# A change to a kernel

A Trainium2 kernel in raw Bass. Each change is traced through the code before it is run; then its result is given, and at the end why.

## The inputs

From the reference program:

~~~python
D_MODEL = 1024
BATCH = 1
SEQ = 1024
DEPTH = 1
CTX_LEN = 256
GRID_W = 64
ROPE_BASE = 10000.0
NORM_EPS = 1e-6
DA_HEADS = 4
DA_QK_DIM = 64
DA_V_DIM = 2 * DA_QK_DIM
DA_WIDTH = DA_HEADS * DA_V_DIM
Q_BLOCK = 128
GLA_HEADS = 4
GLA_K_DIM = 64
GLA_V_DIM = 128
GLA_WIDTH = GLA_HEADS * GLA_V_DIM
GLA_GATE_RANK = 16
GLA_GATE_TAU = 16.0
GLA_CHUNK = 64
MIX_WIDTH = DA_WIDTH + GLA_WIDTH
IN_PROJ_SIZES = (DA_HEADS * 2 * DA_QK_DIM, DA_HEADS * 2 * DA_QK_DIM, DA_WIDTH,
                 GLA_HEADS * GLA_K_DIM, GLA_HEADS * GLA_K_DIM, GLA_WIDTH, GLA_WIDTH,
                 GLA_GATE_RANK, GLA_GATE_RANK)
IN_PROJ_DIM = sum(IN_PROJ_SIZES)
N_GROUPS = 4
EXPERTS_PER_GROUP = 8
N_EXPERTS = N_GROUPS * EXPERTS_PER_GROUP
TOP_K = 2
EXPERT_HIDDEN = 512
DISPATCH_BLOCK = 128
D_RNN = 1024
RNN_BLOCKS = 8
RNN_BLOCK_W = D_RNN // RNN_BLOCKS
CONV_W = 4
LRU_C = 8.0
N_HEADS = 8
QK_NOPE = 128
QK_ROPE = 64
QK_DIM = QK_NOPE + QK_ROPE
V_DIM = 128
Q_LORA = 256
KV_LORA = 256
def setup_inputs(seed=0):
    out = dict(first_inputs(seed))
    for name, value in second_inputs(seed + 1).items():
        if name != "x":
            out[name + "_2"] = value
    return out
def setup_inputs(seed=0):
    import zlib
    import numpy as np
    out = dict(_drawn_inputs(seed))
    spreads = {}
    factors = {'norm_mix_g': 3.309,
     'norm_ffn_g': 3.288,
     'da_lambda': 6.051,
     'da_subln_g': 3.209,
     'gla_gate_b': 2.945,
     'gla_norm_g': 5.729,
     'router_group_b': 8.0,
     'router_expert_b': 4.739,
     'lru_ba_2': 46.541,
     'lru_bx_2': 33.235,
     'q_norm_g_2': 4.217,
     'qk_norm_q_g_2': 3.609,
     'qk_norm_k_g_2': 4.458,
     'router_bg_2': 13.088,
     'router_be_2': 4.722}
    for name, (base, spread) in spreads.items():
        noise = np.random.default_rng([zlib.crc32(name.encode()), seed]).standard_normal(out[name].shape)
        drawn = base * np.exp(spread * noise) if base else spread * noise
        out[name] = jnp.asarray(drawn.astype(out[name].dtype))
    for name, factor in factors.items():
        out[name] = (out[name] * factor).astype(out[name].dtype)
    return out
~~~

## The kernel

This version passes the check below. Parts that the changes do not touch are left out, as marked.

~~~python
from contextlib import ExitStack
from itertools import accumulate
import numpy as np
import concourse.bass as bass
from concourse import mybir
P = 128
F32 = mybir.dt.float32
F32R = mybir.dt.float32r
I32 = mybir.dt.int32
U32 = mybir.dt.uint32
ALU = mybir.AluOpType
ACT = mybir.ActivationFunctionType
AX_X = mybir.AxisListType.X
BANK = 512
D = 1024
KD = D // P
T = 1024
TT = T // P
# ... lines 19 to 21 left out
        self.eng, self.sem, self.n, self.base = eng, sem, 0, 0
    def mark(self, ins):
        ins.then_inc(self.sem, 1)
        self.n += 1
    def settle(self):
        self.eng.wait_ge(self.sem, self.base + self.n)
    def link(self, ins):
        self.mark(ins)
        self.settle()
# ... lines 31 to 34 left out
        self.nc, self.ctx, self.stage_sems = nc, ctx, []
        self.first, self.early = ExitStack(), ExitStack()
    def sem(self, name):
        s = self.nc.alloc_semaphore(name)
        self.stage_sems.append(s)
        return s
# ... lines 41 to 44 left out
    def keep(self, name, shape, dt=F32):
        return self.ctx.enter_context(self.nc.sbuf_tensor(name, shape, dt))
# ... lines 47 to 52 left out
    core.ident = core.keep("ident", [P, P])
    core.eps = core.keep("eps", [P, 1])
    core.ones = core.keep("ones", [P, P])
    core.chunk_incl = core.keep("chunk_incl", [P, P])
    core.chunk_suffix = core.keep("chunk_suffix", [P, P])
    core.before = core.keep("before", [P, P])
    core.causal = core.keep("causal", [P, P])
def column_rows(inp):
    rows = lambda a: a.rearrange("(n p) -> n p", p=P)
    first = [("b_ada", rows(inp["b_ada"][0])[0:2 * KD]), ("norm_mix_g", rows(inp["norm_mix_g"][0])),
             ("c", rows(inp["c"][0])), ("c_ctx", rows(inp["c_ctx"]))]
# ... lines 64 to 103 left out
    turned = core.sem("open_turned")
    half_a, half_v = core.sem("open_half_a"), core.sem("open_half_v")
# ... lines 106 to 118 left out
        sb = lambda name, shape: ctx.enter_context(nc.sbuf_tensor("open_" + name, shape, F32))
        slab = sb("slab", [P, KD, RUN])
        xt = sb("xt", [P, n, D])
        ht = sb("ht", [P, 2, KD, P])
# ... lines 123 to 125 left out
        st = sb("st", [P, n, 4])
        ps = ctx.enter_context(nc.psum_tensor("open_ps", [P, BANKS, BANK], F32))
        ps_c = ctx.enter_context(nc.psum_tensor("open_ps_c", [P, BANK], F32))
# ... lines 129 to 185 left out
                def turn_rows_of(j):
                    total = rows_at[j][1].shape[1]
                    pe.wait_ge(v_loaded[j], 16 * len(rows_at[j][0]))
                    nc.tensor.transpose(ps_v[:, j, 0:total], flat[j][0:total, :], core.ident[0:total, 0:total]) \
                        .then_inc(v_turned, 1)
# ... lines 191 to 249 left out
                def root(i):
                    act.wait_ge(squared, i + 1)
                    nc.scalar.activation(st[:, i, 1:2], st[:, i, 0:1], ACT.Sqrt, scale=1.0 / D,
                                         bias=core.eps[:]).then_inc(root_ready, 1)
# ... lines 254 to 285 left out
                def normalise(i):
                    dve.wait_ge(root_ready, i + 1)
                    ch.link(V.reciprocal(st[:, i, 2:3], st[:, i, 1:2]))
                    V.tensor_scalar(xt[:, i], xt[:, i], st[:, i, 2:3], None, ALU.mult).then_inc(xn_ready, 1)
# ... lines 290 to 347 left out
def pair(core, ctx, name, shape, side="left"):
# ... lines 349 to 351 left out
        self.parts, self.each = parts, each
# ... lines 353 to 357 left out
def keep_running(core, dst, count):
    for _ in range(count):
        core.nc.tensor.matmul(dst, core.ident[:], core.ones[:], start=True, stop=True)
# ... lines 361 to 364 left out
        last = nc.tensor.matmul(dst, a_high, b_high, start=False, stop=(k == len(terms) - 1))
# ... lines 366 to 368 left out
def linear(core, name, h, kc, tokens, w, out, features_first, n_slabs, tail=0, S=512):
# ... lines 370 to 394 left out
        ps = ctx.enter_context(nc.psum_tensor(f"{name}_ps", [P, BUF, BANK], F32))
# ... lines 396 to 566 left out
    turned, placed = core.sem("inproj_turned"), core.sem("inproj_placed")
# ... lines 568 to 573 left out
        sb = lambda n, sh: ctx.enter_context(nc.sbuf_tensor(f"inproj_{n}", sh, F32))
# ... lines 575 to 580 left out
        ps = ctx.enter_context(nc.psum_tensor("inproj_ps", [P, BUF, BANK], F32))
        ps_r = ctx.enter_context(nc.psum_tensor("inproj_ps_r", [P, BANK], F32))
        ps_t = ctx.enter_context(nc.psum_tensor("inproj_ps_t", [P, 2, BANK], F32))
# ... lines 584 to 756 left out
    core.v1, core.at1 = place_columns(core, "v1", tables[0])
    core.v2, core.at2 = place_columns(core, "v2", tables[1])
    core.mods = core.keep_early("mods", [P, 2, 2 * KD])
    core.mix_scale = core.keep_early("mix_scale", [P, 2, KD])
    core.cond = core.keep_early("cond", [P, KD, LANE])
    core.pick_wide = core.keep_early("pick_wide", [P, P])
    with ExitStack() as ctx:
        n_ctx = inp["ctx"].shape[1] // P
        hT = pair(core, ctx, "h1T", [P, KD, (n_ctx + TT) * P], side="right")
        shift = [core.mods[:, j, 0:KD] for j in range(2)]
        tiles = [(inp["ctx"][0, i * P:(i + 1) * P, :], core.mix_scale[:, 1], shift[1]) for i in range(n_ctx)]
# ... lines 768 to 774 left out
def diff_attention(core, inp, proj, qT, kT, mix, beyond_rows, early):
# ... lines 776 to 781 left out
    with ExitStack() as ctx:
        sb = lambda n, s, d=F32: ctx.enter_context(nc.sbuf_tensor("da_" + n, s, d))
# ... lines 784 to 790 left out
        small_in = core.sem("da_small_in")
# ... lines 792 to 808 left out
        G = len(GROUPS)
        assert G == 3
        TURN_LAG, WEIGH_LAG = 2, 3
        with ExitStack() as c2:
            s2 = lambda n, s, d=F32: c2.enter_context(nc.sbuf_tensor("da_" + n, s, d))
# ... lines 814 to 993 left out
def turn_normed(core, name, o, sums, g, mix):
    nc = core.nc
    H = o.shape[2]
    high, low = mix
    rooted, own = core.sem(f"{name}_rooted"), core.sem(f"{name}_dve")
    scaled, turned = core.sem(f"{name}_scaled"), core.sem(f"{name}_turned")
    high_done, low_done = core.sem(f"{name}_high_done"), core.sem(f"{name}_low_done")
    with ExitStack() as ctx:
        ps = ctx.enter_context(nc.psum_tensor(f"{name}_ps", [P, 3, BANK], F32))
# ... lines 1003 to 1051 left out
        sb = lambda n, s: ctx.enter_context(core.nc.sbuf_tensor("gla_" + n, s, F32, side="right"))
        HK = GLA_H * GLA_K
        self.inp, self.proj, self.low_rank = inp, proj, low_rank
# ... lines 1055 to 1059 left out
        self.small_in = core.sem("gla_small_in")
# ... lines 1061 to 1076 left out
def gated_linear_attention(core, inp, proj, low_rank, mod_rows, right, early, close_early):
# ... lines 1078 to 1083 left out
    with ExitStack() as ctx:
        sb = lambda n, s, d=F32: ctx.enter_context(nc.sbuf_tensor("gla_" + n, s, d))
# ... lines 1086 to 1090 left out
        g = sb("gain", [P, 1])
        gr = sb("gr", [P, TT, HV])
        x_in, small_in = early.x_in, early.small_in
# ... lines 1094 to 1123 left out
        with ExitStack() as c2:
            s2 = lambda n, s, d=F32: c2.enter_context(nc.sbuf_tensor("gla_" + n, s, d))
# ... lines 1126 to 1371 left out
        turned = core.sem("gla_turned")
# ... lines 1373 to 1380 left out
        with ExitStack() as c2:
            s2 = lambda n, s, d=F32: c2.enter_context(nc.sbuf_tensor("gla_" + n, s, d))
# ... lines 1383 to 1386 left out
            ps_c = c2.enter_context(nc.psum_tensor("gla_ps_c", [P, 2, 2, 2, P], F32))
            ps_o = c2.enter_context(nc.psum_tensor("gla_ps_o", [P, 2, 2, BANK], F32))
            ps_t = c2.enter_context(nc.psum_tensor("gla_ps_t", [P, 2, BANK], F32))
# ... lines 1390 to 1392 left out
            with nc.Block(no_gpsimd_drain=True) as block:
                @block.tensor
                def _(pe):
# ... lines 1396 to 1427 left out
                    def turn(n):
# ... lines 1429 to 1488 left out
                def _(act):
                    nc.scalar.activation(gr[:], gr[:], ACT.Silu).then_inc(silu_done, 1)
                    def root(n):
                        act.wait_ge(o_done, n + 1)
                        if n >= 1:
                            act.wait_ge(squared, n * GLA_H)
                        for h in range(GLA_H):
                            nc.scalar.activation(junk[:, h], head(n, h), ACT.Square, accum_out=st[:, n, 0, h:h + 1]).then_inc(squared, 1)
                        act.wait_ge(squared, (n + 1) * GLA_H)
                        nc.scalar.activation(st[:, n, 1], st[:, n, 0], ACT.Sqrt, scale=1.0 / GLA_V, bias=core.eps[:]) \
                            .then_inc(rooted, 1)
                    def take_high(n):
                        act.wait_ge(turned, n + 1)
# ... lines 1502 to 1519 left out
    def __init__(self, core, ctx, name, G, rt, side="left"):
        sb = lambda n, s, d=F32: ctx.enter_context(core.nc.sbuf_tensor(f"{name}_{n}", s, d, side=side))
        self.G, self.E = G, rt.E
        self.lg = sb("lg", [P, TT, G + rt.E])
# ... lines 1524 to 1526 left out
        self.first, self.beyond = sb("first", [P, rt.E]), sb("beyond", [P, rt.E])
        self.gp = sb("gp", [P, TT, 8])
# ... lines 1529 to 1549 left out
class SplitWeights:
    RB, EACH = 3, 2
    def __init__(self, core, name, w):
        self.core, self.name = core, name
# ... lines 1554 to 1558 left out
    def place_raw(self, ctx, side="left"):
        self.raw = ctx.enter_context(self.core.nc.sbuf_tensor(f"{self.name}_raw", [P, self.RB, D], F32, side=side))
    def place(self, ctx, upto, side="left"):
# ... lines 1562 to 1571 left out
        self.core.nc.scalar.copy(self.high[k // self.EACH][:, k % self.EACH], self.raw[:, k % self.RB]).then_inc(self.high_done, 1)
    def split_low(self, dve, k):
# ... lines 1574 to 1580 stand in the diff
    XB, HB = 3, 2
    x_in = [core.sem(f"{name}_x_in{b}") for b in range(XB)]
    small_in = core.sem(f"{name}_small_in")
    gain_in = core.sem(f"{name}_gain_in")
    late_in = core.sem(f"{name}_late_in")
    w_split = weights.split
    done = core.sem(f"{name}_done")
# ... lines 1588 to 1595 stand in the diff
    stored = [core.sem(f"{name}_stored{b}") for b in range(XB)]
    h_stored = [core.sem(f"{name}_h_stored{b}") for b in range(HB)]
    high, low = hT
    with ExitStack() as ctx:
        sb = lambda n, s, d=F32: ctx.enter_context(nc.sbuf_tensor(f"{name}_{n}", s, d))
        if weights.raw is None:
            weights.place_raw(ctx)
        weights.place(ctx, KD)
        raw, w_h, w_l = weights.raw, Joined(weights.high, weights.EACH), Joined(weights.low, weights.EACH)
        xt, yt, ht = sb("x", [P, XB, D]), sb("y", [P, XB, D]), sb("h", [P, HB, D])
# ... lines 1606 to 1611 stand in the diff
            gain_vector, gain = gain[0], sb("gain", [P, D])[:]
        ps = ctx.enter_context(nc.psum_tensor(f"{name}_ps", [P, 2, 2 * BANK], F32))
        ps_t = ctx.enter_context(nc.psum_tensor(f"{name}_ps_t", [P, 2 * BANK], F32))
        ps_l = ctx.enter_context(nc.psum_tensor(f"{name}_ps_l", [P, 2, BANK], F32))
        halves = [slice(h * BANK, (h + 1) * BANK) for h in range(2)]
        with nc.Block(no_gpsimd_drain=True) as block:
            @block.sync
            def _(sp):
                for k in range(weights.asked, KD):
                    weights.load(sp, k)
                for i in range(XB):
                    sp.dma_start(xt[:, i], x[i * P:(i + 1) * P, :]).then_inc(x_in[i], 16)
                for tile, row in late:
# ... lines 1625 to 1634 stand in the diff
            @block.tensor
            def _(pe):
# ... lines 1637 to 1640 left out
                def product_part(i, h, k):
                    for n, (a, b) in enumerate(terms(i, h, k)):
# ... lines 1643 to 1665 stand in the diff
                    keep_running(core, ps[:, 0, 0:P], 14)
                for k in range(KD):
                    pe.wait_ge(w_split, k + 1)
                    for i in range(2):
                        for h in range(2):
# ... lines 1671 to 1694 stand in the diff
                    weights.split_high(act, k)
                def root(i):
                    act.wait_ge(added, i + 1)
                    if i >= 1:
                        act.wait_ge(summed, i)
                    nc.scalar.activation(sq, yt[:, i % XB], ACT.Square, accum_out=st[:, i, 0:1]).then_inc(summed, 1)
                    act.wait_ge(summed, i + 1)
                    nc.scalar.activation(st[:, i, 1:2], st[:, i, 0:1], ACT.Sqrt, scale=1.0 / D, bias=core.eps[:]) \
                        .then_inc(rooted, 1)
                def keep(i):
# ... lines 1705 to 1722 stand in the diff
                for k in range(weights.ready, KD):
                    weights.split_low(dve, k)
                ch = Chain(dve, own)
                wide = lambda a: a.rearrange("p (q k) -> p q k", k=KD)
                def add_up(i):
                    b = i % XB
                    dve.wait_ge(done, i + 1)
                    dve.wait_ge(x_in[b], 16 * (i // XB + 1))
# ... lines 1731 to 1736 stand in the diff
                        y = yt[:, b]
                    V.tensor_tensor(yt[:, b], y, xt[:, b], ALU.add).then_inc(added, 1)
                def normalise(i):
                    b = i % HB
                    dve.wait_ge(rooted, i + 1)
# ... lines 1742 to 1748 stand in the diff
                    scaled = V.scalar_tensor_tensor(h, wide(yt[:, i % XB]), st[:, i, 2:3], wide(gain), ALU.mult, ALU.mult)
                    if shift is None:
                        scaled.then_inc(h_ready, 1)
# ... lines 1752 to 1769 stand in the diff
                    ch.link(V.max(q.gm[:, i], q.gp[:, i]))
                    ch.link(V.max_index(q.gi[:, i], q.gm[:, i], q.gp[:, i]))
                    ch.link(V.tensor_copy(q.gif[:, i:i + 1], q.gi[:, i, 0:1]))
                    ch.link(V.tensor_scalar(q.gsel[:, i], q.idx[:, 0:G], q.gif[:, i:i + 1], None, ALU.is_equal))
                    dve.wait_ge(logits_read, i + 1)
                    ch.link(V.tensor_tensor(q.prod[:], lg[:, i, G:GE].rearrange("p (g e) -> p g e", e=EPG),
                                            q.gsel[:, i].unsqueeze(2).broadcast_to([P, G, EPG]), ALU.mult))
                    ch.link(V.reduce_sum(q.ein[:, i], q.prod[:].rearrange("p g e -> p e g"), AX_X))
                    ch.link(V.max(q.em[:, i], q.ein[:, i]))
                    ch.link(V.max_index(q.ei[:, i], q.em[:, i], q.ein[:, i]))
                    ch.link(V.tensor_copy(q.eif[:, i], q.ei[:, i, 0:2]))
                    ch.link(V.scalar_tensor_tensor(q.eif[:, i], q.gif[:, i:i + 1].broadcast_to([P, 2]), float(EPG), q.eif[:, i],
                                                   ALU.mult, ALU.add))
                    ch.link(V.tensor_tensor(q.picks[:, i], q.idx[:, 0:q.E].unsqueeze(1).broadcast_to([P, 2, q.E]),
                                            q.eif[:, i].unsqueeze(2).broadcast_to([P, 2, q.E]), ALU.is_equal))
                    ch.link(V.tensor_tensor(q.both[:, i], q.picks[:, i, 0], q.picks[:, i, 1], ALU.add))
                    ch.link(V.tensor_tensor(q.earlier[:, i + 1], q.earlier[:, i], q.both[:, i], ALU.add))
# ... lines 1787 to 1812 stand in the diff
                choice.number(nc, rt).then_inc(numbered, 1)
                for i in range(TT):
                    b = i % XB
                    pool.wait_ge(added, i + 1)
                    pool.dma_start(out[i * P:(i + 1) * P, :], yt[:, b]).then_inc(stored[b], 16)
                    pool.wait_ge(h_ready, i + 1)
                    pool.dma_start(rows_out[i * P:(i + 1) * P, :], ht[:, i % HB]).then_inc(h_stored[i % HB], 16)
                for b in range(XB):
                    pool.wait_ge(stored[b], 16 * len(range(b, TT, XB)))
                for b in range(HB):
                    pool.wait_ge(h_stored[b], 16 * len(range(b, TT, HB)))
# ... lines 1824 to 1833 left out
        self.over = beyond_blocks(slots)
        self.steps = -(-(T - slots) // P)
# ... lines 1836 to 1843 left out
def route(core, name, choice, rt, weights):
# ... lines 1845 to 1847 left out
    G, lg = choice.G, choice.lg
# ... lines 1849 to 1854 left out
    with ExitStack() as ctx:
        sb = lambda n, s, d=F32: ctx.enter_context(nc.sbuf_tensor(f"{name}_{n}", s, d))
        idx, tok, own_row, thr = choice.idx, choice.tok, choice.own_row, choice.thr
        first, beyond = choice.first, choice.beyond
# ... lines 1859 to 1861 left out
        gx = sb("gx", [P, TT, G])
# ... lines 1863 to 1876 left out
        bcmp = sb("bcmp", [1, OVER, E])
        bef = sb("bef", [1, OVER])
        ps_r = ctx.enter_context(nc.psum_tensor(f"{name}_ps_r", [P, TT, E], F32))
        ps_c = ctx.enter_context(nc.psum_tensor(f"{name}_ps_c", [P, BANK], F32))
        ps_t = ctx.enter_context(nc.psum_tensor(f"{name}_ps_t", [P, BANK], F32))
        with nc.Block(no_gpsimd_drain=True) as block:
            @block.sync
            def _(sp):
                weights.load_first(sp)
            @block.gpsimd
# ... lines 1887 to 1889 left out
            def _(pe):
                flat = lambda a: a.rearrange("p t e -> p (t e)")
                nc.tensor.matmul(flat(ps_r[:]), core.before[:], flat(both[:]), start=True, stop=False)
# ... lines 1893 to 1898 stand in the diff
                    last = nc.tensor.matmul(ps_t[:, 0:NE], hot_s[:, n, :], hot_b[:, n, :], start=(n == 0),
# ... lines 1900 to 1908 left out
            def _(dve):
                ch = Chain(dve, own)
                V = nc.vector
                wide = lambda a, n: a.unsqueeze(2).broadcast_to([P, TT, n])
                wide2 = lambda a: a.unsqueeze(2).broadcast_to([P, TT // 2, 2 * NE])
                V.tensor_tensor(gx[:], lg[:, :, 0:G], wide(gm[:, :, 0], G), ALU.subtract).then_inc(shifted, 1)
# ... lines 1915 to 2000 left out
        last = {i % self.RAW: part for i, part in enumerate(self.order)}
# ... lines 2002 to 2046 left out
def expert_lanes(core, name, rt, xn_rows, weights, tables, F, gate, y_rows, ahead):
    nc = core.nc
    KF = F // P
# ... lines 2050 to 2053 left out
    sem = lambda n: core.sem(f"{name}_{n}")
# ... lines 2055 to 2057 left out
    gu_done, silu_done, h_ready = sem("gu_done"), sem("silu_done"), sem("h_ready")
# ... lines 2059 to 2064 left out
    over_h_ready, over_h_turned, over_hT_ready, over_y_done = (sem(f"over_{n}") for n in ("h_ready", "h_turned", "hT_ready", "y_done"))
# ... lines 2066 to 2069 left out
    with ExitStack() as ctx:
        sb = lambda n, s, d=F32: ctx.enter_context(nc.sbuf_tensor(f"{name}_{n}", s, d))
# ... lines 2072 to 2076 left out
        hT = sb("hT", [P, KF, P])
# ... lines 2078 to 2315 left out
def pairs_to_output(core, name, rt, xn_rows, weights, tables, F, y_rows, x_rows, out):
    nc = core.nc
    KF = F // P
# ... lines 2319 to 2331 left out
    h_ready = core.sem(f"{name}_h_ready")
# ... lines 2333 to 2341 left out
    over_h_ready, over_h_turned, over_hT_ready, over_y_done = (core.sem(f"{name}_over_{n}") for n in ("h_ready", "h_turned", "hT_ready", "y_done"))
# ... lines 2343 to 2349 left out
    with ExitStack() as ctx:
        sb = lambda n, s, d=F32: ctx.enter_context(nc.sbuf_tensor(f"{name}_{n}", s, d))
# ... lines 2352 to 2357 left out
        hT = sb("hT", [P, KF, P])
# ... lines 2359 to 2370 left out
        with nc.Block(no_gpsimd_drain=True) as block:
# ... lines 2372 to 2619 left out
            def _(dve):
# ... lines 2621 to 2633 left out
                def copy_h(half, par):
# ... lines 2635 to 2637 left out
                    nc.vector.tensor_copy(hT[:].rearrange("p k t -> p (k t)"), ps_h[:, 0:KF * P]).then_inc(hT_ready, 1)
# ... lines 2639 to 2644 left out
                for counter in (xT_ready[1], y_copied[1], h_ready, hT_ready):
                    dve.sem_inc(counter, 1)
# ... lines 2647 to 2667 left out
                def over_half(j):
# ... lines 2669 to 2676 left out
                    nc.vector.tensor_copy(hT[:].rearrange("p k t -> p (k t)"), ps_h[:, 0:KF * P]).then_inc(over_hT_ready, 1)
# ... lines 2678 to 2683 left out
                for i in range(TT):
                    for z, (added, rest) in enumerate(((first_added, xt[:, i]), (second_added, out_row(i)))):
# ... lines 2686 to 2688 left out
                        nc.vector.scalar_tensor_tensor(out_row(i), y_row(i, z), rt.weight[:, i, z:z + 1], rest, ALU.mult, ALU.add) \
                            .then_inc(added, 1)
def used_blocks(eng, rt):
    return eng.value_load(rt.used[0:1, 0:1], min_val=0, max_val=rt.over)
def in_groups(eng, rt, used, body):
    with eng.Fori(0, rt.over // BEYOND_EACH) as group:
# ... lines 2695 to 2697 left out
def ffn1(core, inp, mix, right, mod_rows, x1, xn, y, x3, s):
    nc = core.nc
    with ExitStack() as ctx:
        core.ctx_keep = lambda n, s, d: ctx.enter_context(nc.sbuf_tensor(n, s, d))
        rt = Routing(core, "rt1", inp["expert_w_gate"].shape[1], SLOTS1)
        router = [inp[n][0] for n in ("router_group_w", "router_expert_w", "router_group_b", "router_expert_b")]
        G = router[0].shape[1]
        F = inp["expert_w_gate"].shape[3]
        weights = [inp[n][0] for n in ("expert_w_gate", "expert_w_up", "expert_w_down")]
        with ExitStack() as c2:
            choice = Choice(core, c2, "pick1", G, rt)
            ctx_rows = ExitStack()
            ffn_rows = ctx_rows.enter_context(nc.sbuf_tensor("ffn_rows", [P, 2, D], F32))
# ... lines 2711 to 2717 stand in the diff
            ring = LaneWeights(core, c2, ctx_ahead, "exp1", rt.first_over, *weights)
            ahead = SumAhead(core, ring.lent, inp, x1, inp["w_in_2"][0][:, LATENT])
            route(core, "route1", choice, rt, ring)
            expert_lanes(core, "exp1", rt, xn, ring, weights, F, core.gate_rows[:, 1], y, ahead)
        with ExitStack() as c2:
            uT = pair(core, c2, "u1T", [P, KD, T])
            combine_norms(core, inp, rt, y, x1, core.gate_rows, x3, uT, ahead, s["c_rows"])
# ... lines 2725 to 2729 left out
class SumAhead:
    FIRST = 3
# ... lines 2732 to 2747 left out
def combine_norms(core, inp, rt, y_rows, x, r, out, uT, ahead, c_rows):
    nc = core.nc
    YB, XB, IB = 3, 3, ahead.FIRST
# ... lines 2751 to 2768 left out
    h_ready = core.sem("cn_h_ready")
    turned = core.sem("cn_turned")
    high_done = core.sem("cn_high_done")
    low_done = core.sem("cn_low_done")
    stored = [core.sem(f"cn_stored{b}") for b in range(XB)]
    high, low = uT
    with ExitStack() as ctx:
        sb = lambda n, s: ctx.enter_context(nc.sbuf_tensor(f"cn_{n}", s, F32))
# ... lines 2777 to 2779 left out
        xt, r, x3, h = ahead.xt, r, sb("x3", [P, XB, D]), sb("h", [P, 2, D])
        st = sb("st", [P, TT, 6])
        ps = ctx.enter_context(nc.psum_tensor("cn_ps", [P, 2, 2 * BANK], F32))
        ps_c = ctx.enter_context(nc.psum_tensor("cn_ps_c", [P, 2, 2, BANK], F32))
        with nc.Block(no_gpsimd_drain=True) as block:
# ... lines 2785 to 2814 left out
            def _(act):
# ... lines 2816 to 2831 left out
                def root(i, x, ready, at, summed, done):
                    act.wait_ge(ready, i + 1)
                    if i >= 2:
                        act.wait_ge(turned, i - 1)
                    nc.scalar.activation(h[:, i % 2], x, ACT.Square, accum_out=st[:, i, at:at + 1]) \
                        .then_inc(summed, 1)
                    act.wait_ge(summed, i + 1)
                    nc.scalar.activation(st[:, i, at + 1:at + 2], st[:, i, at:at + 1], ACT.Sqrt, scale=1.0 / D,
                                         bias=core.eps[:]).then_inc(done, 1)
# ... lines 2841 to 2869 left out
            def _(dve):
                ch = Chain(dve, own)
                V = nc.vector
                def add_up(i):
                    rr, w = r[:, i % 2], rt.weight
                    if i < IB:
                        dve.wait_ge(ahead.x_first, 16)
                    else:
                        dve.wait_ge(x_in[i % IB], 16 * (i // IB))
                    dve.wait_ge(y_in[i % YB], 32 * (i // YB + 1))
                    V.scalar_tensor_tensor(rr, y[i % YB][0][:], w[:, i, 0:1], xt[:, i % IB], ALU.mult, ALU.add).then_inc(first_added, 1)
                    dve.wait_ge(first_added, i + 1)
                    V.scalar_tensor_tensor(rr, y[i % YB][1][:], w[:, i, 1:2], rr, ALU.mult, ALU.add).then_inc(x2_ready, 1)
                def normalise(i):
                    dve.wait_ge(rooted, i + 1)
                    if i >= XB:
                        dve.wait_ge(stored[i % XB], 16 * (i // XB))
                    ch.link(V.reciprocal(st[:, i, 2:3], st[:, i, 1:2]))
                    V.scalar_tensor_tensor(x3[:, i % XB], r[:, i % 2], st[:, i, 2:3], g_final, ALU.mult, ALU.mult) \
                        .then_inc(x3_ready, 1)
# ... lines 2890 to 2930 left out
            def _(pe):
                def turn(i):
# ... lines 2933 to 2961 left out
def recurrent_branch(core, inp, uT, hg, gate_cols, gT):
# ... lines 2963 to 2990 left out
    with ExitStack() as ctx:
        sb = lambda n, s, d=F32: ctx.enter_context(nc.sbuf_tensor("rnn_" + n, s, d))
# ... lines 2993 to 3002 left out
        ps = ctx.enter_context(nc.psum_tensor("rnn_ps", [P, 2, 2 * BANK], F32))
# ... lines 3004 to 3007 left out
        with nc.Block(no_gpsimd_drain=True) as block:
# ... lines 3009 to 3125 left out
            def _(dve):
# ... lines 3127 to 3155 left out
                for c in range(ALL):
                    if c + 1 < ALL:
                        split_slab(c + 1)
                    if c < KD:
# ... lines 3160 to 3164 left out
                        for j in range(1, CONV):
                            ins = V.scalar_tensor_tensor(xc[:, b], xp[b][:, j:j + T], tap(j), xc[:, b], ALU.mult, ALU.add)
# ... lines 3167 to 3189 left out
def mla_front(core, inp, c_rows, qnT, knT, qrT, krT, vt, rq):
    nc = core.nc
    H, C = MLA_H, 256
    SCALE = QK ** -0.5
# ... lines 3194 to 3500 left out
def mla_attention(core, name, qnT, knT, qrT, krT, v, rq, o_pair, next_slab):
    nc = core.nc
    LAG, HELD = 4, 4
    H = MLA_H
# ... lines 3505 to 3517 left out
    with ExitStack() as ctx:
# ... lines 3519 to 3527 left out
        with nc.Block(no_gpsimd_drain=True) as block:
# ... lines 3529 to 3596 left out
            def _(act):
                def exponential(n):
# ... lines 3599 to 3604 left out
                    nc.scalar.activation(p[:, b, 0:(qt + 1) * P], ps[:, n % 2, 0:(qt + 1) * P], ACT.Exp,
                                         bias=st[:, b, 1:2], scale=rq[:, qt, h:h + 1], accum_out=ls[:, b, 0:1]) \
# ... lines 3607 to 3678 left out
def merged_product(core, name, oT, first_slab, aT, gT, mT, next_weights):
# ... lines 3680 to 3686 left out
    done = core.sem(f"{name}_done")
    ga_done, gb_done = core.sem(f"{name}_ga_done"), core.sem(f"{name}_gb_done")
    a_gated, b_gated = core.sem(f"{name}_a_gated"), core.sem(f"{name}_b_gated")
    added = core.sem(f"{name}_added")
    high_done, merged = core.sem(f"{name}_high_done"), core.sem(f"{name}_merged")
    o_h, o_l = oT
    with ExitStack() as ctx:
# ... lines 3694 to 3699 left out
        with nc.Block(no_gpsimd_drain=True) as block:
# ... lines 3701 to 3743 left out
            def _(act):
                def split(c):
                    act.wait_ge(w_in, 16 * (c + 1))
                    if c >= BUF:
                        act.wait_ge(done, c - BUF + 1)
# ... lines 3749 to 3756 left out
                for c in range(KD):
                    if c + 1 < KD:
                        gates(c + 1)
                    act.wait_ge(added, c + 1)
                    nc.scalar.copy(mT[0][:, c], a[:, c % BUF]).then_inc(high_done, 1)
# ... lines 3762 to 3773 left out
            def _(dve):
# ... lines 3775 to 3779 left out
                for c in range(KD):
                    b = c % BUF
                    dve.wait_ge(gb_done, c + 1)
                    dve.wait_ge(done, c + 1)
# ... lines 3784 to 3786 left out
                    V.tensor_tensor(a[:, b], a[:, b], gb[:, b], ALU.add).then_inc(added, 1)
                    dve.wait_ge(high_done, c + 1)
                    low_part(nc, mT[1][:, c], a[:, b], mT[0][:, c]).then_inc(merged, 1)
# ... lines 3790 to 3798 left out
def mixer2(core, inp, x3, s, x4, xn, router, new_choice, rt):
    nc = core.nc
    with ExitStack() as ctx:
# ... lines 3802 to 3814 left out
        mT = pair(core, ctx, "mergedT", [P, KD, T])
        weights = SplitWeights(core, "out2", inp["w_out_2"][0])
        weights.place_raw(ctx)
        weights.place(ctx, 2)
# ... lines 3819 to 3825 stand in the diff
    nc = core.nc
    with ExitStack() as ctx:
        core.ctx_keep = lambda n, s, d: ctx.enter_context(nc.sbuf_tensor(n, s, d))
        rt = Routing(core, "rt2", inp["exp_w1_2"].shape[1], P // 2)
        router = [inp[n][0] for n in ("router_wg_2", "router_we_2", "router_bg_2", "router_be_2")]
        G = router[0].shape[1]
        F = inp["exp_w1_2"].shape[3]
        weights = [inp[n][0] for n in ("exp_w1_2", "exp_w3_2", "exp_w2_2")]
        with ExitStack() as c2:
            choice = mixer2(core, inp, x3, s, x4, xn, router, lambda: Choice(core, c2, "pick2", G, rt, "right"), rt)
            pairs = PairWeights(core, c2, "exp2", *weights)
            route(core, "route2", choice, rt, pairs)
            pairs_to_output(core, "exp2", rt, xn, pairs, weights, F, y, x4, out)
# ... lines 3839 to 3847 left out
def program(nc, inp, out):
# ... lines 3849 to 3851 left out
    with ExitStack() as ctx:
# ... lines 3853 to 3855 left out
        mod_rows = scratch("mod_rows", (4, D))
# ... lines 3857 to 3872 left out
        x1, x3, x4 = (scratch(f"x{i}", (T, D)) for i in (1, 3, 4))
# ... lines 3874 to 3896 left out
~~~

## The check

Each version is built for the chip and then run in the instruction-level simulator with its race detector on. The run must end, and the outputs must be finite and agree with the reference within bounds. A version can fail by a data race, a semaphore race, a deadlock, NaN or inf, wrong values, a read of memory that it has not written, or a refusal by the build. The simulator fills memory that was never written with NaN and refuses most reads of bytes that still belong to an earlier tile.

## Change 1, to the kernel above

~~~diff
--- before.py
+++ after.py
@@ -1574,7 +1574,7 @@
         dve.wait_ge(self.high_done, k + 1)
         high, low = (t[k // self.EACH][:, k % self.EACH] for t in (self.high, self.low))
         low_part(self.core.nc, low, self.raw[:, k % self.RB], high).then_inc(self.split, 1)
-def residual_norm(core, name, hT, weights, x, gate, out, gain, shift, rows_out, router, choice, rt, late=()):
+def residual_norm(core, name, hT, weights, x, gate, out, gain, shift, columns, rows_out, router, choice, rt, late=()):
     nc = core.nc
     wg, we, bg, be = router
     G, GE = wg.shape[1], wg.shape[1] + we.shape[1]
@@ -1588,8 +1588,10 @@
     own = core.sem(f"{name}_dve")
     added = core.sem(f"{name}_added")
     summed, rooted = core.sem(f"{name}_summed"), core.sem(f"{name}_rooted")
-    h_ready, turned = core.sem(f"{name}_h_ready"), core.sem(f"{name}_turned")
-    half_a, half_v = core.sem(f"{name}_half_a"), core.sem(f"{name}_half_v")
+    h_ready, turned, kept = core.sem(f"{name}_h_ready"), core.sem(f"{name}_turned"), core.sem(f"{name}_kept")
+    columns_in, wr_scaled = core.sem(f"{name}_columns_in"), core.sem(f"{name}_wr_scaled")
+    shift_weighed, shift_done = core.sem(f"{name}_shift_weighed"), core.sem(f"{name}_shift_done")
+    shift_taken = core.sem(f"{name}_shift_taken")
     logits_done, logits_read = core.sem(f"{name}_logits_done"), core.sem(f"{name}_logits_read")
     numbered = core.sem(f"{name}_numbered")
     lg = choice.lg
@@ -1606,6 +1608,8 @@
         sq, turn = raw[:, 0], raw[:, 1:3].rearrange("p b (k t) -> p b k t", t=P)
         st = sb("st", [P, TT, 3])
         wr, bias = sb("wr", [P, KD, GE]), sb("bias", [P, GE])
+        wr_gain, column = sb("wr_gain", [P, KD, GE]), sb("column", [P, len(columns), KD])
+        of_shift = sb("of_shift", [P, GE])
         if isinstance(gain, bass.AP):
             gain_vector = None
         else:
@@ -1625,10 +1629,12 @@
                     sp.dma_start(tile, row.partition_broadcast(P)).then_inc(late_in, 16)
                 if gain_vector is not None:
                     sp.dma_start(gain, gain_vector.partition_broadcast(P)).then_inc(gain_in, 16)
-                sp.dma_start(wr[:, :, 0:G], wg.rearrange("(p k) n -> p k n", p=P)).then_inc(small_in, 16)
-                sp.dma_start(wr[:, :, G:GE], we.rearrange("(p k) n -> p k n", p=P)).then_inc(small_in, 16)
+                sp.dma_start(wr[:, :, 0:G], wg.rearrange("(k p) n -> p k n", p=P)).then_inc(small_in, 16)
+                sp.dma_start(wr[:, :, G:GE], we.rearrange("(k p) n -> p k n", p=P)).then_inc(small_in, 16)
                 sp.dma_start(bias[:, 0:G], bg.partition_broadcast(P)).then_inc(small_in, 16)
                 sp.dma_start(bias[:, G:GE], be.partition_broadcast(P)).then_inc(small_in, 16)
+                for c, vector in enumerate(columns):
+                    sp.dma_start(column[:, c], vector.rearrange("(k p) -> p k", p=P)).then_inc(columns_in, 16)
                 for i in range(XB, TT):
                     sp.wait_ge(added, i - XB + 1)
                     sp.dma_start(xt[:, i % XB], x[i * P:(i + 1) * P, :]).then_inc(x_in[i % XB], 16)
@@ -1643,23 +1649,25 @@
                         last = nc.tensor.matmul(ps[:, i % 2, halves[h]], a, b, start=(k == 0 and n == 0),
                                                 stop=(k == KD - 1 and n == 2))
                     return last
+                steps = [(h, k) for h in range(2) for k in range(KD)]
+                def product_steps(i, first, behind):
+                    for h, k in steps[first:behind]:
+                        last = product_part(i, h, k)
+                    if behind == len(steps):
+                        last.then_inc(done, 1)
                 def turn_rows_of(i):
-                    pe.wait_ge(h_ready, i + 1)
+                    pe.wait_ge(added, i + 1)
                     if i >= 1:
-                        pe.wait_ge(half_a, i)
-                        pe.wait_ge(half_v, i)
+                        pe.wait_ge(kept, i)
                     for k in range(KD):
-                        last = nc.tensor.transpose(ps_t[:, k * P:(k + 1) * P], ht[:, i % HB, k * P:(k + 1) * P], core.ident[:])
+                        last = nc.tensor.transpose(ps_t[:, k * P:(k + 1) * P], yt[:, i % XB, k * P:(k + 1) * P], core.ident[:])
                     last.then_inc(turned, 1)
                 def logits(i):
-                    pe.wait_ge(half_a, i + 1)
-                    pe.wait_ge(half_v, i + 1)
-                    if i == 0:
-                        pe.wait_ge(small_in, 64)
+                    pe.wait_ge(kept, i + 1)
                     if i >= 2:
                         pe.wait_ge(logits_read, i - 1)
                     for k in range(KD):
-                        last = nc.tensor.matmul(ps_l[:, i % 2, 0:GE], turn[:, i % 2, k, :], wr[:, k, :],
+                        last = nc.tensor.matmul(ps_l[:, i % 2, 0:GE], turn[:, i % 2, k, :], wr_gain[:, k, :],
                                                 start=(k == 0), stop=(k == KD - 1))
                     last.then_inc(logits_done, 1)
                 if weights.ready == 0:
@@ -1671,24 +1679,37 @@
                             last = product_part(i, h, k)
                         if k == KD - 1:
                             last.then_inc(done, 1)
+                pe.wait_ge(wr_scaled, 1)
+                if shift is not None:
+                    pe.wait_ge(shift_weighed, 1)
+                    nc.tensor.matmul(ps_l[:, 1, 0:GE], core.ones[:], of_shift[:], start=True, stop=True).then_inc(shift_done, 1)
                 for i in range(2, TT):
                     pe.wait_ge(added, i - 1)
-                    for k in range(KD):
-                        product_part(i, 0, k)
+                    if i == 2:
+                        product_steps(i, 0, 6)
+                        turn_rows_of(0)
+                        product_steps(i, 6, 10)
+                        if shift is not None:
+                            pe.wait_ge(shift_taken, 1)
+                        logits(0)
+                        product_steps(i, 10, 14)
+                        turn_rows_of(1)
+                        product_steps(i, 14, 16)
+                        continue
                     if i == 3:
-                        turn_rows_of(1)
-                        logits(0)
-                    if i == 4:
+                        product_steps(i, 0, 2)
                         logits(1)
-                    if i >= 4:
-                        logits(i - 2)
-                    for k in range(KD):
-                        last = product_part(i, 1, k)
-                    last.then_inc(done, 1)
-                    turn_rows_of(0 if i == 2 else i - 1)
-                logits(TT - 2)
+                    product_steps(i, 2 if i == 3 else 0, 6)
+                    turn_rows_of(i - 1)
+                    product_steps(i, 6, 10)
+                    logits(i - 1)
+                    product_steps(i, 10, 16)
+                pe.wait_ge(added, TT - 1)
+                keep_running(core, ps[:, 0, 0:P], 8 if gate is not None else 3)
                 turn_rows_of(TT - 1)
+                keep_running(core, ps[:, 0, 0:P], 4)
                 logits(TT - 1)
+                keep_running(core, ps[:, 0, 0:P], 12)
             @block.scalar
             def _(act):
                 for k in range(weights.ready, KD):
@@ -1705,18 +1726,16 @@
                     act.wait_ge(turned, i + 1)
                     if i >= 2:
                         act.wait_ge(logits_done, i - 1)
-                    nc.scalar.copy(turn[:, i % 2, 0:4].rearrange("p k t -> p (k t)"), ps_t[:, 0:BANK]).then_inc(half_a, 1)
+                    nc.scalar.copy(turn[:, i % 2].rearrange("p k t -> p (k t)"), ps_t[:]).then_inc(kept, 1)
                 act.wait_ge(w_split, KD)
-                for i in range(TT):
-                    if i == 2:
-                        keep(0)
-                    if i == 3:
-                        keep(1)
-                    if i >= 3:
-                        keep(i - 1)
+                root(0)
+                root(1)
+                keep(0)
+                keep(1)
+                for i in range(2, TT):
                     root(i)
-                keep(TT - 1)
-                act.wait_ge(half_a, TT)
+                    keep(i)
+                act.wait_ge(kept, TT)
             @block.vector
             def _(dve):
                 V = nc.vector
@@ -1731,6 +1750,7 @@
                     if i >= XB:
                         dve.wait_ge(stored[b], 16 * (i // XB))
                         dve.wait_ge(h_ready, i - XB + 1)
+                        dve.wait_ge(turned, i - XB + 1)
                     y = ps[:, i % 2]
                     if gate is not None:
                         ch.link(V.tensor_tensor(yt[:, b], y, gate, ALU.mult))
@@ -1742,7 +1762,6 @@
                     if i == 0 and gain_vector is not None:
                         dve.wait_ge(gain_in, 16)
                     if i >= HB:
-                        dve.wait_ge(turned, i - HB + 1)
                         dve.wait_ge(h_stored[b], 16 * (i // HB))
                     ch.link(V.reciprocal(st[:, i, 2:3], st[:, i, 1:2]))
                     h = feature_major(ht[:, b])
@@ -1752,18 +1771,27 @@
                     else:
                         ch.link(scaled)
                         V.tensor_tensor(h, h, wide(shift), ALU.add).then_inc(h_ready, 1)
-                def keep(i):
-                    dve.wait_ge(turned, i + 1)
-                    if i >= 2:
-                        dve.wait_ge(logits_done, i - 1)
-                    V.tensor_copy(turn[:, i % 2, 4:].rearrange("p k t -> p (k t)"), ps_t[:, BANK:]).then_inc(half_v, 1)
+                def weigh_columns():
+                    dve.wait_ge(small_in, 64)
+                    dve.wait_ge(columns_in, 16 * len(columns))
+                    over = lambda c: column[:, c].unsqueeze(2).broadcast_to([P, KD, GE])
+                    ch.link(V.tensor_tensor(wr_gain[:], wr[:], over(0), ALU.mult))
+                    if shift is not None:
+                        ch.link(V.tensor_tensor(wr[:], wr[:], over(1), ALU.mult))
+                        V.reduce_sum(of_shift[:], wr[:].rearrange("p k e -> p e k"), AX_X).then_inc(shift_weighed, 1)
+                    dve.sem_inc(wr_scaled, 1)
+                def take_shift():
+                    dve.wait_ge(shift_done, 1)
+                    V.tensor_tensor(bias[:], ps_l[:, 1, 0:GE], bias[:], ALU.add).then_inc(shift_taken, 1)
+                    dve.wait_ge(shift_taken, 1)
                 def read(i):
                     dve.wait_ge(logits_done, i + 1)
                     if i == 0:
-                        dve.wait_ge(small_in, 64)
                         dve.wait_ge(numbered, 1)
-                    ch.mark(V.tensor_tensor(choice.gp[:, i, 0:G], ps_l[:, i % 2, 0:G], bias[:, 0:G], ALU.add))
-                    V.tensor_tensor(lg[:, i], ps_l[:, i % 2, 0:GE], bias[:], ALU.add).then_inc(logits_read, 1)
+                    ch.mark(V.scalar_tensor_tensor(choice.gp[:, i, 0:G], ps_l[:, i % 2, 0:G], st[:, i, 2:3], bias[:, 0:G],
+                                                   ALU.mult, ALU.add))
+                    V.scalar_tensor_tensor(lg[:, i], ps_l[:, i % 2, 0:GE], st[:, i, 2:3], bias[:], ALU.mult, ALU.add) \
+                        .then_inc(logits_read, 1)
                 def choose(i):
                     q = choice
                     ch.settle()
@@ -1787,26 +1815,24 @@
                 if late:
                     dve.wait_ge(late_in, 16 * len(late))
                 dve.wait_ge(w_split, KD)
-                for i in range(TT):
-                    if i == 3:
-                        keep(1)
-                    if i >= 3:
-                        for j in {3: (0,), 4: (1, 2)}.get(i, (i - 2,)):
-                            read(j)
-                            choose(j)
+                weigh_columns()
+                add_up(0)
+                add_up(1)
+                if shift is not None:
+                    take_shift()
+                normalise(0)
+                normalise(1)
+                read(0)
+                choose(0)
+                for i in range(2, TT):
                     add_up(i)
                     if i == 2:
-                        keep(0)
-                    if i >= 3:
-                        keep(i - 1)
+                        read(1)
+                        choose(1)
                     normalise(i)
-                read(TT - 2)
-                keep(TT - 1)
-                choose(TT - 2)
-                read(TT - 1)
-                choose(TT - 1)
+                    read(i)
+                    choose(i)
                 dve.wait_ge(logits_read, TT)
-                dve.wait_ge(half_v, TT)
                 ch.settle()
             @block.gpsimd
             def _(pool):
@@ -1893,6 +1919,7 @@
                 nc.tensor.matmul(flat(ps_r[:]), core.ones[:], flat(earlier[:, 0:TT]), start=False, stop=True)
                 last = nc.tensor.matmul(ps_c[:, 0:E], core.ones[:], earlier[:, TT], start=True, stop=True)
                 last.then_inc(ranks_done, 1)
+                keep_running(core, ps_c[:, P:2 * P], 24)
                 for n in range(2 * TT):
                     if n % TT == 0:
                         pe.wait_ge(hot_ready, n // TT + 1)
@@ -2711,7 +2738,7 @@
             late = [(core.gate_rows[:, 0], mod_rows[0]), (core.gate_rows[:, 1], mod_rows[1]),
                     (ffn_rows[:, 1], mod_rows[2]), (ffn_rows[:, 0], mod_rows[3])]
             residual_norm(core, "outproj", mix, SplitWeights(core, "outproj", inp["w_out"][0]), inp["x"][0], core.gate_rows[:, 0], x1,
-                          ffn_rows[:, 0], ffn_rows[:, 1], xn, router, choice, rt, late=late)
+                          ffn_rows[:, 0], ffn_rows[:, 1], (mod_rows[3], mod_rows[2]), xn, router, choice, rt, late=late)
             ctx_rows.close()
             right.close()
             ctx_ahead = ExitStack()
@@ -3819,7 +3846,7 @@
         merged_product(core, "mout", o_pair, first_slab, s["aT"], s["gT"], mT, weights)
         raw.close()
         choice = new_choice()
-        residual_norm(core, "out2", mT, weights, x3, None, x4, [inp["norm2_g_2"][0]], None, xn, router, choice, rt)
+        residual_norm(core, "out2", mT, weights, x3, None, x4, [inp["norm2_g_2"][0]], None, (inp["norm2_g_2"][0],), xn, router, choice, rt)
     core.end_stage()
     return choice
 def second_block(core, inp, x3, s, x4, xn, y, out):
~~~

### Trace

1. Hunks in order.
   - `residual_norm` gains a parameter `columns`.
   - `half_a`/`half_v` become `kept`. New semaphores are `columns_in`, `wr_scaled`, `shift_weighed`, `shift_done` and `shift_taken`.
   - New SBUF: `wr_gain` [P,8,GE], `column` [P,len,8], `of_shift` [P,GE].
   - Sync: the `wr` layout changes from `(p k)` to `(k p)`, and column loads are added.
   - Tensor: transposes read `yt` instead of `ht`, logits use `wr_gain`, a shift product goes to `ps_l[:, 1]`, the order is new, and warm-up matmuls are added.
   - Scalar: one copy of both `ps_t` banks. Vector: `weigh_columns`, `take_shift`, rescaled `read`, new order.
   - `route`: 24 warm-up matmuls into `ps_c[:, P:2*P]`.
   - Two call sites pass `columns`.

2. Does the algebra match? Logits were ((y·r·gain)+shift)·W + b. Now they are r·(y·(gain·W)) + shift·W + b. `st[:, i, 2:3]` is r from `ch.link(V.reciprocal(...))`. Natural chunk k of `yt` holds features k*128+p, which matches `(k p) n -> p k n` and `(k p) -> p k`. `mod_rows[3]` feeds `ffn_rows[:, 0]`, the gain, and `mod_rows[2]` feeds the shift, the same order as `over(0)`, `over(1)`. The product of all-ones with `of_shift` sums over partitions. The values agree up to fp32 rounding.

3. Who writes the new buffers before their first read? `small_in` reaches 64 after four loads. `columns_in` reaches 16*len, so 32 or 16, with every issued load counted. `wr_gain` is linked before `wr` is multiplied in place, and that product is linked before `reduce_sum`. `dve.sem_inc(wr_scaled, 1)` is a sequencer operation, which could pass an unfinished engine instruction; but `wr_gain` was already settled by its link, and `of_shift` has its own engine-attached `shift_weighed`. Closed.

4. Startup without deadlock? PE makes done=2, then waits `wr_scaled`. DVE posts it before `add_up(0)`, so neither waits on the other. The shift product goes to `ps_l` bank 1. DVE then makes added=2 and takes the shift. PE at i=2 needs added 1, runs six steps, and transposes tile 0 (turned 1). ACT needs added 2 for `root(1)`, then `keep(0)` gives kept 1. PE needs shift_taken 1 before `logits(0)`. After that come `turn_rows_of(1)` with kept 1 and added 2, and done=3. At i=3 `logits(1)` needs kept 2, from `keep(1)` after turned 2; it overwrites bank 1 only after shift_taken.

5. Middle trip, i=4. PE needs added 3. `turn_rows_of(3)` needs added 4 and kept 3. `add_up(4-1)` needs done 4, posted at the end of PE's i=3. `logits(3)` needs kept 4 and logits_read 2. DVE has read 0, 1 and 2 by then. ACT's `keep(3)` needs turned 4 and logits_done 2. The cycle is open and proceeds.

6. Slot reuse: `add_up(3)` rewrites `yt[:, 0]`. Its readers are the transpose, the square, DVE's normalise and the store. `turned` 1, rooted 1 (waited in `normalise(0)`), h_ready 1 and stored[0] 16 cover all four. `ht` is no longer read by PE, so dropping `turned` from `normalise` leaves only the `h_stored` reader, still waited for. `turn` slot 0 is rewritten by `keep(2)` after logits_done 1.

7. Last trips: done=8 ends product 7. `pe.wait_ge(added, TT - 1)` gives added 7, so `add_up(6)` has left `ps[:, 0]`. The warm-up writes bank 0 of that pair while `add_up(7)` reads `ps[:, 1]`, other banks. `turn_rows_of(7)` needs added 8 and kept 7; `logits(7)` needs kept 8 and logits_read 6. All arrive.

8. Operands: `scalar_tensor_tensor` in `read` takes one PSUM tensor, an SBUF [P,1] scalar and SBUF `bias`. `take_shift` takes one PSUM input as well. The two-bank ScalarE read of `ps_t` waits for `turned`, and PE's next write waits for `kept`. The extra SBUF is about 1.4 KiB in the first call; the total cannot be formed from printed lines.

9. `route`: `ps_c` is `[P, BANK]` in F32, 2 KiB, a single bank's worth. `last` writes `ps_c[:, 0:E]` and posts `ranks_done`. Immediately after it come 24 matmuls writing `ps_c[:, P:2*P]`, that is bytes 512 to 1023 of the same bank, in all four quadrants. Is a reader of columns 0 to E-1 kept away? Those counts exist only in PSUM, so VectorE or ScalarE must read them there, released by `ranks_done`. The increment is attached to the matmul before the warm-up, so the reader can start while the 24 are still running. No semaphore is posted between the warm-up and PE's next wait, `hot_ready`, and that wait stands behind the warm-up, so it cannot hold the warm-up back.

10. Does disjoint bytes save it? The Trainium skill's PSUM page states that a TensorE write and a VectorE or ScalarE access in one bank and quadrant collide even at disjoint columns, raise PSUM_COLLISION and mostly return wrong data to the reader. The guard has to be by bank and quadrant. Before the change PE's next work went to `ps_t`, another buffer, behind `hot_ready`. The reading line itself is among the omitted ones, so its delay after `ranks_done` is not visible; any delay would be timing, not order, unless it waits on a later PE increment. The first later PE work needs `hot_ready`, for slots that depend on these counts.

11. Weighing: the reordered `residual_norm` closes in every count tried. The remaining fault is the unordered write in `route` into the bank whose counts are being read. It is met in the first `route` call. The doubt is whether the checker tracks banks or only bytes, and the omitted reader. The forecast is a PSUM bank conflict reported as a data race.

Verdict before the run: it fails with a data race (chance of passing: 40 in 100).

### Result

The version was refused by the build.

~~~text
ValueError: Your last dimension for scratch_mod_rows ap.ap=[[1, 128], [128, 8]] isn't contiguous! This results in O(n) DMAs for 1 element each. Fix or silence with `dma_start(..., allow_slow_non_contiguous=True)` or `with nc.allow_non_contiguous_dma(reason=...)`, which add [1, 1] padding
  line 3904, in program: ffn1(core, inp, mix, right, mod_rows, x1, xn1, y1, x3, s)
  line 2740, in ffn1: residual_norm(core, "outproj", mix, SplitWeights(core, "outproj", inp["w_out"][0]), inp["x"][0], core.gate_rows[:, 0], x1,
  line 1622, in residual_norm: @block.sync
  line 1637, in _: sp.dma_start(column[:, c], vector.rearrange("(k p) -> p k", p=P)).then_inc(columns_in, 16)
~~~

## Trying a fix

The build refuses `column[:, c], vector.rearrange("(k p) -> p k", p=P)` for `scratch_mod_rows`: its pattern `[[1, 128], [128, 8]]` steps 1 over 128 partitions and 128 over 8 chunks, so each of 1024 elements is a separate run. The change set this off by adding column loads in natural-chunk order. The call in `mixer2` passes `norm2_g_2` through the same line. The repair chosen here uses contiguous column rows and one feature order throughout. With `(p k)`, the column pattern is `[[8, 128], [1, 8]]`; partition p and chunk k hold feature 8p+k. Both `wr` loads must return to that order, and the transpose must take every eighth column of `yt`. This needs no extra buffer or semaphore and keeps the logits independent of `ht`. Silencing the message would keep the single-element transfers.

~~~diff
--- before.py
+++ after.py
@@ -1630,10 +1630,10 @@
                 if gain_vector is not None:
                     sp.dma_start(gain, gain_vector.partition_broadcast(P)).then_inc(gain_in, 16)
-                sp.dma_start(wr[:, :, 0:G], wg.rearrange("(k p) n -> p k n", p=P)).then_inc(small_in, 16)
-                sp.dma_start(wr[:, :, G:GE], we.rearrange("(k p) n -> p k n", p=P)).then_inc(small_in, 16)
+                sp.dma_start(wr[:, :, 0:G], wg.rearrange("(p k) n -> p k n", p=P)).then_inc(small_in, 16)
+                sp.dma_start(wr[:, :, G:GE], we.rearrange("(p k) n -> p k n", p=P)).then_inc(small_in, 16)
                 sp.dma_start(bias[:, 0:G], bg.partition_broadcast(P)).then_inc(small_in, 16)
                 sp.dma_start(bias[:, G:GE], be.partition_broadcast(P)).then_inc(small_in, 16)
                 for c, vector in enumerate(columns):
-                    sp.dma_start(column[:, c], vector.rearrange("(k p) -> p k", p=P)).then_inc(columns_in, 16)
+                    sp.dma_start(column[:, c], vector.rearrange("(p k) -> p k", p=P)).then_inc(columns_in, 16)
                 for i in range(XB, TT):
                     sp.wait_ge(added, i - XB + 1)
@@ -1660,6 +1660,7 @@
                     if i >= 1:
                         pe.wait_ge(kept, i)
+                    chunks = yt[:, i % XB].rearrange("p (q k) -> p k q", k=KD)
                     for k in range(KD):
-                        last = nc.tensor.transpose(ps_t[:, k * P:(k + 1) * P], yt[:, i % XB, k * P:(k + 1) * P], core.ident[:])
+                        last = nc.tensor.transpose(ps_t[:, k * P:(k + 1) * P], chunks[:, k], core.ident[:])
                     last.then_inc(turned, 1)
                 def logits(i):
~~~

Each partition now loads 8 adjacent column values. `wr`, `column` and the transposed `yt` all use feature 8p+k, so the products and shift sum still match. No count or allocation changes. The risks are acceptance of the transpose's stride of 8 elements, the unseen SBUF total, and the `ps_c` warm-up beside its likely reader, which the refusal may have hidden. The semaphore counts in `residual_norm` close, so a pass is more likely than not. Chance of passing: 77 in 100.

The patched version failed with a data race.

~~~text
PsumBankConflict: PSUM bank conflict (core 0): DVE READ(route1_ps_c) and the earlier PE WRITE(route1_ps_c) both use PSUM bank 1, partitions 0-31, and nothing orders them: the earlier instruction is PE instruction #3671 and engine DVE is only synchronized with PE instructions through #3661. Two engines may not access one 2048-byte PSUM bank within the same 32-partition quadrant at the same time, reads included and whether or not their bytes overlap (here partitions 0-127 on PE and 0-127 on DVE): the bank is one single-ported RAM per partition and the hardware does not arbitrate. On trn2 the NEFF runs to completion and NRT reports TRAINIUM_NC_ERROR_TYPE_PSUM_COLLISION (NRT_EXEC_COMPLETED_WITH_ERR, code 1004), a colliding read can return corrupted data and a colliding Activation or DVE write is mostly dropped; measured for every pairing of a PE write, an Activation read or write and a DVE read or write in one block, clean across quadrants and across banks. Order the two with a semaphore wait, or put them on different banks. (neuron-cc's scheduler fences such pairs, in a pass concourse d
~~~

### A second try, on top of the first

The build refusal is gone; the run reached a second fault that it hid, the one in steps 9 and 10 of the trace. `last.then_inc(ranks_done, 1)` covers the counts in `ps_c[:, 0:E]`. The change then added 24 matmuls into `ps_c[:, P:2 * P]`, in the same bank. The DVE read of `route1_ps_c` is synchronized with PE only through #3661, while the conflicting write is #3671. The message is cut after the hardware account. The repair tried here keeps the 24 off the bank being read. `ps_t` fills its own bank, and PE first uses it after the warm-up, behind `hot_ready`; its matmul with `n == 0` starts the sum anew. Moving the increment behind the warm-up would also order the read, but it would make the reader wait for matmuls it does not need.

~~~diff
--- before.py
+++ after.py
@@ -1921,5 +1921,5 @@
                 last = nc.tensor.matmul(ps_c[:, 0:E], core.ones[:], earlier[:, TT], start=True, stop=True)
                 last.then_inc(ranks_done, 1)
-                keep_running(core, ps_c[:, P:2 * P], 24)
+                keep_running(core, ps_t[:, P:2 * P], 24)
                 for n in range(2 * TT):
                     if n % TT == 0:
~~~

The `ps_c` counts get no PE write after `ranks_done`. In `ps_t`, the warm-up and the later sum are both PE work, in queue order, and any reader of that sum likely waits for its last matmul. `start=(n == 0)` clears the bank's bits before that sum. No allocation or count changes. In `residual_norm`, the final warm-ups are ordered by `added` 7. What remains open is the second `residual_norm` call and the stages not yet reached. Chance of passing: 87 in 100.

The patched version passed the check.

The pass confirms both repairs together, the second `residual_norm` call included; nothing was run on a chip. The patch cures both faults: the column vectors load in contiguous rows of 8, and the 24 warm-up matmuls keep clear of the counts. It gives up one part of the change, the natural feature order in `wr`, `column` and the transposes, which now read `yt` at a step of 8. All the warm-up matmuls remain. The second try rests in part on left-out lines: the reader of `ps_t` and the rest of PE's work in `route` are not printed, so that this reader waits for the last matmul, and that PE writes `ps_c` no more after `ranks_done`, is borne out only by the pass.

## Why change 1 failed

Here the builder refused a DMA whose access pattern has a last dimension that is not contiguous, as nothing in the code allows it; the reason comes from the message. The Trainium skill's DMA page gives the cost behind it: one descriptor per element. Before the change, the vectors were loaded by `partition_broadcast` and the router weights kept `n` last. The second fault falls under the PSUM rule of step 10, which the checker applies by bank and quadrant.

On a chip. The build refuses this version, so no program exists and nothing reaches a chip.

The trace in hindsight. Step 2 is right on the feature order, but it looked at `(k p) -> p k` for nothing else and left out the step of its last dimension. Step 3 then counted `columns_in` for the same loads, and step 8 checked operands only for VectorE, ScalarE and PSUM. It was assumed that a correctly indexed DMA is an acceptable one. The printed `column_rows` was a hint: it keeps vectors as `"(n p) -> n p"`, contiguous in p.

Steps 9 and 10 hold: once the refusal was mended, the first try's run reported that race. Step 11 called it the remaining fault, but the build stopped before it, so the forecast kind of failure was wrong for this version. Its doubt about banks or bytes is answered: the checker tracks banks. The patched version sends the 24 matmuls to `ps_t`.

Step 8's "about 1.4 KiB" is slightly high for the first call. With GE = 36 the new buffers take 1152 + 64 + 144 = 1360 bytes per partition, about 1.3 KiB.

To carry over. To a raw Bass kernel, when a change adds a `dma_start` or changes the access pattern of one, write out the step and count of the last dimension on each side before following its semaphore: if that dimension steps by more than one element over a count above 1, as `[128, 8]` does here, and nothing in the call or in a context around it allows it, this builder refuses the DMA even where the indexing is right.
